# A change to a kernel

A Trainium2 kernel in raw Bass. Each change is traced through the code before it is run; then its result is given, and at the end why.

## The inputs

From the reference program:

~~~python
D_MODEL = 1024
BATCH = 1
SEQ = 1024
DEPTH = 1
DEC_BATCH = 8
DEC_SEQ = 8
PAST_LEN = 8192
PAGE_SIZE = 128
N_META = 16
H_A = 4
DK_A = 128
DV_A = 128
D_QK_A = H_A * DK_A
D_A = H_A * DV_A
D_QKV_A = 2 * D_QK_A + D_A
CONV_A = 4
H_B = 8
P_B = 64
D_B = H_B * P_B
G_B = 2
N_B = 128
D_XBC = D_B + 2 * G_B * N_B
CONV_B = 4
D_C = 512
CONV_C = 3
D_MIX = D_A + D_B + D_C
CHUNK = 64
PROJ_SPLITS = (D_QKV_A, D_A, H_A, H_A, D_XBC, D_B, H_B, D_C, D_C, D_C)
D_PROJ = D_QKV_A + D_A + 2 * H_A + D_XBC + D_B + H_B + 3 * D_C
N_EGROUPS = 4
EXP_PER_GROUP = 4
N_EXPERTS = N_EGROUPS * EXP_PER_GROUP
TOP_K = 2
D_FF_E = 256
EPS = 1e-6
kernel_name = "hymba_gdn_ssd_shortconv_hmoe_step"
~~~

The reference program's inputs, by name, type and shape:

~~~text
x_prompt: float32 [1, 1024, 1024]
x_sample: float32 [8, 8, 1024]
state_gdn: float32 [1, 8, 4, 128, 128]
state_gdn_conv: float32 [1, 8, 3, 1536]
state_ssd: float32 [1, 8, 8, 64, 128]
state_ssd_conv: float32 [1, 8, 3, 1024]
state_sconv: float32 [1, 8, 2, 512]
meta_tokens: float32 [16, 1024]
norm1_w: float32 [1, 1024]
w_in: float32 [1, 1024, 5136]
conv_a_w: float32 [1, 4, 1536]
a_log_a: float32 [1, 4]
dt_bias_a: float32 [1, 4]
onorm_a_w: float32 [1, 128]
conv_b_w: float32 [1, 4, 1024]
conv_b_b: float32 [1, 1024]
a_log_b: float32 [1, 8]
dt_bias_b: float32 [1, 8]
d_skip_b: float32 [1, 8]
onorm_b_w: float32 [1, 512]
conv_c_w: float32 [1, 3, 512]
w_out: float32 [1, 1536, 1024]
norm2_w: float32 [1, 1024]
w_router_g: float32 [1, 1024, 4]
w_router_e: float32 [1, 1024, 16]
w_gate: float32 [1, 16, 1024, 256]
w_up: float32 [1, 16, 1024, 256]
w_down: float32 [1, 16, 256, 1024]
final_norm_w: float32 [1024]
~~~

## The kernel

This version passes the check below. Parts that the changes do not touch are left out, as marked.

~~~python
from contextlib import ExitStack
import numpy as np
import concourse.bass as bass
from concourse import mybir
F32 = mybir.dt.float32
F32R = mybir.dt.float32r
ALU = mybir.AluOpType
ACT = mybir.ActivationFunctionType
AX = mybir.AxisListType
P = 128
D = 1024
KD = D // P
# ... lines 13 to 16 left out
T = TP + TS
NT, TW = 3, T // 3
HA, DK = 4, 128
HB, PB, GB, NB = 8, 64, 2, 128
CH = 104
NCH = TP // CH
W_A, W_C = 4, 3
NCONV, NZ, NC = 20, 8, 4
# ... lines 25 to 32 left out
NQKV = 3 * HA
# ... lines 34 to 54 left out
def take_lo(dve, dst, src, hi):
    return dve.tensor_tensor(dst, src, hi.bitcast(F32), ALU.subtract)
# ... lines 57 to 62 left out
class Gates:
# ... lines 64 to 109 left out
    def constants(self, dve):
        dve.memset(self.mask, 1.0).then_inc(self.set, 1)
        dve.wait_ge(self.set, 4)
        dve.memset(self.mask[:, 0:TP].rearrange("p (c t) -> p c t", t=CH)[:, :, 0:1], 0.0).then_inc(self.set, 1)
        dve.memset(samples(self.mask, TP, LSEQ, 0, 1), 0.0).then_inc(self.set, 1)
    def arithmetic_1(self, dve, ps_free):
# ... lines 116 to 121 left out
        dve.sem_inc(ps_free, 1)
# ... lines 123 to 132 left out
    def arithmetic_3(self, dve):
# ... lines 134 to 138 left out
        dve.scalar_tensor_tensor(y[gr, :], u[gr, :], -1.0, y[gr, :], ALU.add, ALU.subtract).then_inc(done, 1)
# ... lines 140 to 148 left out
    def arithmetic_6(self, dve):
# ... lines 150 to 154 left out
        dve.tensor_tensor(d[gr, :], d[gr, :], y[gr, :], ALU.subtract).then_inc(done, 1)
        dve.wait_ge(done, 11)
        dve.scalar_tensor_tensor(rows_c[gr, :], rows_c[gr, :], 0.0, d[gr, :], ALU.max, ALU.add).then_inc(done, 1)
    def arithmetic_7(self, dve):
# ... lines 159 to 166 left out
        for start, length in ((0, CH), (TP, LSEQ)):
# ... lines 168 to 170 left out
            dve.tensor_tensor(o, g[:, :, length - 1:length].to_broadcast(list(g.shape)), g,
                              ALU.subtract).then_inc(done, 1)
# ... lines 173 to 182 left out
def projection_phase(nc, io, hn, gates, q, kv, rows, ones, masks, xbc_dram, z_dram, yc_dram):
    with ExitStack() as stack:
# ... lines 185 to 211 left out
        x_loaded, w1_loaded = [m.sem(f"c_x{i}") for i in range(4)], m.sem("c_w1l")
# ... lines 213 to 232 left out
        with nc.Block() as block:
            @block.sync
            def _(sp):
                sp.dma_start(w1[:], io["norm1_w"]).then_inc(w1_loaded, 16)
                for i in range(4):
                    sp.dma_start(x[:, 2 * i:2 * i + 2, :], io["xT"][:, 2 * i:2 * i + 2, :]).then_inc(x_loaded[i], 16)
# ... lines 239 to 257 left out
            def _(pe):
# ... lines 259 to 296 left out
            def _(act):
                act.sem_inc(ps_free[0], 1)
                for h in range(2):
                    act.sem_inc(silu_done[h], 1)
                act.wait_ge(w1_loaded, 16)
                for k in range(KD):
                    act.wait_ge(x_loaded[k // 2], 16)
# ... lines 304 to 361 left out
            def _(pool):
                for h in range(2):
                    pool.sem_inc(out_free[h], 1)
                    pool.sem_inc(tail_done[h], 1)
                    pool.memset(raw[:, h, 0:HIST], 0.0).then_inc(hist_done[h], 1)
                pool.wait_ge(consts, 80)
                def send(dst, h, n):
                    pool.dma_start(dst.rearrange("a p t -> (a p) t"), out[:, h, :]).then_inc(out_sent[h], 16)
                    pool.wait_ge(out_sent[h], n)
                    pool.sem_inc(out_free[h], 1)
                for first, last in ((0, I_X), (I_X, I_Z)):
                    with pool.Fori(first, last) as i:
                        for h in range(2):
# ... lines 375 to 381 left out
                            if first == I_X:
                                pool.wait_ge(silu_done[h], i + 2)
                                send(xbc_dram[bass.ds(i * 2 + (h - NQKV), 1)], h, i * 16 + (1 - I_X) * 16)
# ... lines 385 to 409 left out
            def _(dve):
# ... lines 411 to 417 left out
                for h in range(2):
                    dve.sem_inc(conv_done[h], 1)
                    dve.sem_inc(raw_done[h], 1)
                dve.wait_ge(w1_loaded, 16)
                for k in range(KD):
                    dve.wait_ge(x_hi, k + 1)
                    dve.scalar_tensor_tensor(hn[1][:, k, :], x[:, k, :], w1[:, k:k + 1], hn[0][:, k, :].bitcast(F32),
                                             ALU.mult, ALU.subtract).then_inc(x_lo, 1)
# ... lines 426 to 436 left out
                dve.sem_inc(craw_done, 1)
                dve.sem_inc(yc_done, 1)
                dve.sem_inc(ctail_done, 1)
                def convolve(i, h):
# ... lines 441 to 446 left out
                    dve.sem_inc(ps_free[h], 1)
# ... lines 448 to 481 left out
                for h in range(2):
                    dve.wait_ge(conv_done[h], I_Z + 1)
                    dve.wait_ge(tail_done[h], I_Z + 1)
                    dve.sem_inc(z_done[h], 1)
                with dve.Fori(I_Z, I_C) as i:
                    for h in range(2):
# ... lines 488 to 493 left out
                        dve.sem_inc(ps_free[h], 1)
# ... lines 495 to 497 left out
                for b in range(3 * NC):
                    i, h = divmod(FIRST_C + b, 2)
                    c = b // 3
                    if b % 3 == 0:
# ... lines 502 to 506 left out
                        dve.sem_inc(ps_free[h], 1)
# ... lines 508 to 520 left out
                    if b % 3 == 1:
# ... lines 522 to 529 left out
                        dve.sem_inc(ps_free[h], 1)
# ... lines 531 to 537 left out
                    if b % 3 == 2:
# ... lines 539 to 551 left out
                        dve.sem_inc(ps_free[h], 1)
# ... lines 553 to 557 left out
    def __init__(self, m, name, names, before=()):
        self.sem, self.names, self.n, self.before = m.sem(name), names, len(names), list(before)
# ... lines 560 to 564 left out
def bc(col, n):
    return col.unsqueeze(2).to_broadcast([col.shape[0], col.shape[1], n])
R_G, R_SSD, R_Q, R_K, R_B, NROWS = 0, 4, 12, 16, 20, 24
class Columns:
    def __init__(self, m):
        self.a, self.b = m.sb("col_a", [CH, NCH + 1, 4, NR]), m.sb("col_b", [CH, NCH + 1, 2, NR])
        self.er, self.xd = m.sb("col_er", [CH, NCH + 1, NR]), m.sb("col_xd", [CH, NCH + 1, HB])
        self.root = m.sb("col_root", [CH, NCH + 1, HA])
    def of(self, c, n=CH):
        a, b = self.a[0:n, c], self.b[0:n, c]
        return dict(ssd=a[:, 1, HA:NR], sub=a[:, 2, 0:HA], add=a[:, 3, 0:HA], dt=b[:, 1, HA:NR],
                    kd=self.er[0:n, c, 0:HA], xd=self.xd[0:n, c], root=self.root[0:n, c])
# ... lines 577 to 584 left out
REC_POOL = ["q", "t", "qm", "tm", "d", "doff", "d16", "s", "sm"]
def recurrence_phase(nc, io, qkv, x, bcs, rows, columns, ahead, g_dram, masks, xbc_dram):
    L, HP, HPG = CH, HA // 2, HB // GB
    queries, keys, values = qkv
    rows_a, rows_b, rows_c = rows
    with ExitStack() as stack:
        m = Memory(nc, stack)
        p, v = Steps(m, "rc_pe", REC_PE, ["v"]), Steps(m, "rc_dve", REC_DVE)
        a = Steps(m, "rc_act", REC_ACT, ["s_exp", "t_exp", "d_exp"])
        q = Steps(m, "rc_pool", REC_POOL, ["s", "sm", "q", "t", "qm", "tm", "d", "doff", "d16"])
        decayed = m.sem("rc_decayed")
        gs_loaded, gg_loaded, eb_loaded = m.sem("rc_gs"), m.sem("rc_gg"), m.sem("rc_ebl")
        x_loaded, b_loaded, moved = m.sem("rc_xl"), m.sem("rc_bl"), m.sem("rc_moved")
        const_loaded = m.sem("rc_const")
        dve_set, rows_done, rows_sent = m.sem("rc_set"), m.sem("rc_rows"), m.sem("rc_sent")
        turned, cols_done, cols_exp = m.sem("rc_turned"), m.sem("rc_cols"), m.sem("rc_colexp")
        def sb(name, shape):
            return m.sb("rc_" + name, shape)
        heads = [L, HA, L]
        CB = 4
        eps = sb("eps", [64, 1])
        spare = sb("spare", [64, 3])
        neg16, neg_off, neg16_t = sb("neg16", [L, L]), sb("negoff", [L, L]), sb("neg16t", [L, L])
        gb, eb = sb("gb", [L, NROWS - R_SSD, L]), sb("eb", [P, R_B, L])
        dec_t, dec = sb("dect", [L, R_B - R_SSD, L]), sb("dec", [L, 2 * HA, L])
        kd, vb, rhs, drhs = (sb(n, [L, HA, DK]) for n in ("kd", "vb", "rhs", "drhs"))
        M16, mt, lm = sb("m16", heads), sb("mt", heads), sb("lm", heads)
        m2, m2t, m4, m4t, m8 = (sb(n, heads) for n in ("m2", "m2t", "m4", "m4t", "m8"))
        r0, r1, r2, r3 = (sb(n, heads) for n in ("r0", "r1", "r2", "r3"))
        y, yt, y2, y2t, y4 = m2, m2t, m4, m4t, m8
        vv, z1, z2 = r0, r1, r2
        qkt, qg, kg = sb("qkt", heads), sb("qg", [P, HA, L]), sb("kg", [P, HA, L])
        w, S, S1 = sb("w", [L, HA, DK]), sb("s", [P, HA, DK]), sb("s1", [P, HA, DK])
        bt, xdt, xdd = sb("bt", [L, GB, NB]), sb("xdt", [L, HB, PB]), sb("xdd", [L, HB, PB])
        cbt, egs, yst = sb("cbt", [L, HB, L]), sb("egs", [P, 4, L]), sb("yst", [P, 4, L])
        SS, SS1, skip = sb("ss", [P, HB, PB]), sb("ss1", [P, HB, PB]), sb("skip", [P, 4])
        ps = m.ps("rc_ps", [P, 8, 512])
        bank = [ps[:, i, :] for i in range(8)]
        X, Y, Z = (5, 0), (6, 1), (7, 2)
        K, V, KK, QK = bank[1], bank[2], bank[3], bank[4]
        def sq_(b, n=HP):
            return b[0:L, 0:n * L].rearrange("p (h t) -> p h t", h=n)
        def wide(b, n=HP):
            return b[0:L, 0:n * DK].rearrange("p (h t) -> p h t", h=n)
        def tall(b):
            return b[:, 0:HP * L].rearrange("p (h t) -> p h t", h=HP)
        kk_ps = sq_(KK, HA)
        xt_ps = KK[0:L, :].rearrange("p (h t) -> p h t", t=PB)
        cb_ps = QK[0:L, 0:GB * L].rearrange("p (g t) -> p g t", g=GB)
        bt_ps = QK[0:L, GB * L:GB * (L + NB)].rearrange("p (g s) -> p g s", g=GB)
        sy_ps = KK[:, 0:4 * L].rearrange("p (n t) -> p n t", n=4)
        ys_ps = bank[Y[0]][:, 0:4 * L].rearrange("p (n t) -> p n t", n=4)
        full, ident, neg_t, neg = masks[:, 0, :], masks[0:L, 0, 0:L], masks[0:L, 1, 0:L], masks[0:L, 2, 0:L]
        same16 = masks[0:L, 3, 0:L]
        dec_s, dec_q, dec_k = dec_t[:, 0:HB], dec_t[:, HB:HB + HA], dec_t[:, HB + HA:]
        gb_s, gb_q, gb_k, gb_b = gb[:, 0:HB], gb[:, HB:HB + HA], gb[:, HB + HA:HB + 2 * HA], gb[:, HB + 2 * HA:]
        dec_16, dec_off = dec[:, 0:HA], dec[:, HA:]
        def pair(g):
            return slice(g * HP, (g + 1) * HP)
        def over(mask, n):
            return mask.unsqueeze(1).to_broadcast([L, n, L])
        def tokens(ap, c):
            return ap[:, :, c * CH:(c + 1) * CH]
        def waiter(eng):
            def wait(steps, c, name):
                if c >= 0:
                    eng.wait_ge(steps.sem, steps.at(c, name))
            return wait
        block = stack.enter_context(nc.Block())
        @block.sync
        def _(sp):
            wait = waiter(sp)
            def load_gs(c):
                wait(q, c - 1, "s")
                sp.dma_start(gb_s, g_dram[R_SSD:R_Q, c * CH:(c + 1) * CH].partition_broadcast(L)
                             ).then_inc(gs_loaded, 16)
            def load_gg(c):
                wait(q, c - 1, "d")
                sp.dma_start(gb[:, HB:], g_dram[R_Q:, c * CH:(c + 1) * CH].partition_broadcast(L)
                             ).then_inc(gg_loaded, 16)
            def load_eb(c):
                wait(v, c - 1, "sy_state")
                if c:
                    sp.wait_ge(decayed, 2 * c)
                cut = slice(c * CH, (c + 1) * CH)
                sp.dma_start(eb[:], g_dram[0:R_B, cut].partition_broadcast(P)).then_inc(eb_loaded, 16)
# ... lines 671 to 680 stand in the diff
            sp.dma_start(g_dram[R_Q:R_K], rows_b[96:96 + HA, :]).then_inc(rows_sent, 16)
# ... lines 682 to 687 stand in the diff
                load_eb(c)
                if c == 3:
                    sp.dma_start(ahead.gb[:], g_dram[:, TP:T].partition_broadcast(P)).then_inc(ahead.gb_loaded, 16)
            wait(v, NCH - 1, "s1")
            sp.dma_start(io["new_gdn_p"], S[:]).then_inc(moved, 16)
            sp.dma_start(io["new_ssd_p"], SS[:]).then_inc(moved, 16)
            sp.wait_ge(moved, 32)
        @block.gpsimd
        def _(pool):
            wait = waiter(pool)
            def gdn_tables(c):
                col = columns.of(c)
                wait(v, c - 1, "lm")
                wait(v, c - 1, "qkt")
                pool.wait_ge(gg_loaded, 16 * (c + 1))
                pool.tensor_tensor(dec_q, gb_q, bc(col["sub"], L), ALU.subtract).then_inc(q.sem, 1)
                pool.tensor_tensor(dec_k, gb_k, bc(col["sub"], L), ALU.subtract).then_inc(q.sem, 1)
                wait(q, c, "q")
# ... lines 706 to 711 stand in the diff
                pool.tensor_tensor(dec_16, dec_16, over(neg16[:], HA), ALU.add).then_inc(q.sem, 1)
            def ssd_tables(c):
                wait(v, c - 1, "cbt")
                pool.wait_ge(gs_loaded, 16 * (c + 1))
                pool.tensor_tensor(dec_s, gb_s, bc(columns.of(c)["ssd"], L), ALU.subtract).then_inc(q.sem, 1)
                wait(q, c, "s")
                pool.tensor_tensor(dec_s, dec_s, over(neg_t, HB), ALU.add).then_inc(q.sem, 1)
            pool.wait_ge(dve_set, 12)
            pool.wait_ge(cols_done, 1)
            def decay(c):
                wait(a, c, "eb_g")
                wait(v, c - 1, "s1")
                wait(v, c - 1, "ss")
                pool.tensor_tensor(S1[:], S[:], eb[:, R_G:R_SSD, L - 1:L].to_broadcast([P, HA, DK]), ALU.mult
                                   ).then_inc(decayed, 1)
                pool.tensor_tensor(SS1[:], SS[:], eb[:, R_SSD:R_Q, L - 1:L].to_broadcast([P, HB, PB]), ALU.mult
                                   ).then_inc(decayed, 1)
            ssd_tables(0)
            gdn_tables(0)
            pool.wait_ge(dve_set, 3)
            for c in range(1, NCH):
                gdn_tables(c)
                ssd_tables(c)
                decay(c - 1)
            decay(NCH - 1)
        @block.scalar
        def _(act):
            wait = waiter(act)
            def copy(dst, src):
                act.copy(dst, src).then_inc(a.sem, 1)
            def take(name, dst, bank_of, c, g):
                wait(p, c, f"{name}{g}")
                copy(dst[:, pair(g), :], sq_(bank[bank_of[g]]))
            def exp(dst):
                act.activation(dst, dst, ACT.Exp).then_inc(a.sem, 1)
            def gdn_exp(c):
                wait(q, c, "tm")
                exp(dec_t[:, HB:])
                wait(q, c, "d16")
                exp(dec[:])
            def ssd_exp(c):
                wait(q, c, "sm")
                exp(dec_s)
            def eb_exp(c):
                act.wait_ge(eb_loaded, 48 * (c + 1))
                exp(eb[:, R_Q:])
                exp(eb[:, R_G:R_Q, L - 1:L])
                exp(egs[:])
            def scaled(dst, src, col):
                for h in range(HA):
                    ins = act.activation(dst[:, h, :], src[:, h, :], ACT.Copy, scale=col[:, h:h + 1])
                ins.then_inc(a.sem, 1)
            act.wait_ge(dve_set, 12)
            for c in range(NCH + 1):
                n = CH if c < NCH else TS
                act.wait_ge(turned, c + 1)
                at = bank[c % CB][0:n, :].rearrange("p (r c) -> p r c", c=32)
                act.copy(columns.a[0:n, c], at[:, 0:4, 0:NR])
                act.copy(columns.b[0:n, c], at[:, 5:10:4, 0:NR]).then_inc(cols_done, 1)
            act.wait_ge(cols_done, NCH + 1)
            act.activation(columns.root[:], columns.a[:, :, 0, 0:HA], ACT.Ln).then_inc(cols_exp, 1)
            act.wait_ge(cols_exp, 1)
            act.activation(columns.er[:], columns.b[:, :, 0, :], ACT.Exp).then_inc(cols_exp, 1)
            act.activation(columns.root[:], columns.root[:], ACT.Exp, scale=-0.5).then_inc(cols_exp, 1)
            act.wait_ge(cols_exp, 3)
            ssd_exp(0)
            gdn_exp(0)
            for c in range(NCH):
                col = columns.of(c)
                wait(p, c, "v")
                wait(v, c - 1, "rhs")
                scaled(vb, wide(V, HA), col["root"])
                wait(p, c, "k")
                scaled(kd, wide(K, HA), col["kd"])
                take("m2_", m2, (Y[0], X[1]), c, 0)
                take("m2_", m2, (Y[0], X[1]), c, 1)
                eb_exp(c)
                for g in range(2):
                    take("m4_", m4, Y, c, g)
                wait(p, c, "btcb")
                copy(bt[:], bt_ps)
                for g in range(2):
                    take("m8_", m8, Y, c, g)
                for g in range(2):
                    take("y", y, Z, c, g)
                if c + 1 < NCH:
                    gdn_exp(c + 1)
                else:
                    copy(spare[:, 0:1], eps[:])
                    copy(spare[:, 1:2], eps[:])
                for g in range(2):
                    take("y2_", y2, Y, c, g)
                    take("y2t", y2t, Z, c, g)
                wait(p, c, "ds_rhs")
                copy(drhs[:], wide(KK, HA))
                for g in range(2):
                    take("y4_", y4, Y, c, g)
                if c + 1 < NCH:
                    ssd_exp(c + 1)
                else:
                    copy(spare[:, 2:3], eps[:])
                for g in range(2):
                    wait(p, c, f"o{g}")
                    copy(tokens(queries[:, pair(g)], c), tall(bank[X[g]]))
        @block.vector
        def _(dve):
            wait = waiter(dve)
            def tt_(dst, x, z, op):
                dve.tensor_tensor(dst, x, z, op).then_inc(v.sem, 1)
            q0, q1, q2, q3 = (slice(a, a + HA) for a in (0, 32, 64, 96))
            dve.scalar_tensor_tensor(rows_a[q3, :], rows_b[q2, :], -0.5, rows_c[q2, :], ALU.mult, ALU.add).then_inc(rows_done, 1)
            dve.scalar_tensor_tensor(rows_a[q2, :], rows_b[q2, :], 0.5, rows_c[q2, :], ALU.mult, ALU.add).then_inc(rows_done, 1)
            dve.scalar_tensor_tensor(rows_b[q3, :], rows_b[q3, :], -0.5, rows_c[q3, :], ALU.mult, ALU.add).then_inc(rows_done, 1)
            dve.scalar_tensor_tensor(rows_b[q1, :], rows_b[q0, :], -0.5, rows_c[q0, :], ALU.mult, ALU.add).then_inc(rows_done, 1)
            dve.wait_ge(rows_done, 4)
            dve.sem_inc(rows_done, 1)
            dve.memset(eps[:], DK * EPS).then_inc(dve_set, 1)
            dve.memset(S[:], 0.0).then_inc(dve_set, 1)
            dve.memset(SS[:], 0.0).then_inc(dve_set, 1)
            dve.memset(columns.a[:, NCH], 1.0).then_inc(dve_set, 1)
            dve.memset(columns.b[:, NCH], 0.0).then_inc(dve_set, 1)
            dve.tensor_scalar(neg16[:], same16, -NEG, NEG, ALU.mult, ALU.add).then_inc(dve_set, 1)
            dve.tensor_scalar(neg_off[:], same16, NEG, None, ALU.mult).then_inc(dve_set, 1)
            dve.wait_ge(dve_set, 7)
            dve.tensor_tensor(neg16_t[:], neg16[:], neg_t, ALU.add).then_inc(dve_set, 1)
            dve.tensor_tensor(neg_off[:], neg_off[:], neg, ALU.add).then_inc(dve_set, 1)
            dve.wait_ge(dve_set, 9)
            dve.tensor_tensor(neg16[:], neg16[:], neg, ALU.add).then_inc(dve_set, 1)
            dve.scalar_tensor_tensor(neg16_t[:], ident, NEG, neg16_t[:], ALU.mult, ALU.add).then_inc(dve_set, 1)
            dve.wait_ge(dve_set, 11)
            dve.sem_inc(dve_set, 1)
            dve.wait_ge(cols_exp, 2)
            dve.tensor_tensor(columns.xd[:], columns.b[:, :, 1, HA:NR], columns.er[:, :, HA:NR], ALU.mult
                              ).then_inc(dve_set, 1)
            dve.wait_ge(dve_set, 13)
# ... lines 847 to 854 stand in the diff
                def take(name, dst, bank_of, g, view=sq_):
                    wait(p, c, f"{name}{g}")
                    dve.tensor_copy(dst[:, pair(g), :], view(bank[bank_of[g]])).then_inc(v.sem, 1)
                def minus(dst, table, hs):
                    dve.scalar_tensor_tensor(dst[:, hs, :], kk_ps[:, hs, :], -1.0, table[:, hs, :], ALU.mult,
                                             ALU.mult).then_inc(v.sem, 1)
                wait(a, c, "d_exp")
                wait(p, c, "kk")
                for g in range(2):
                    minus(M16, dec_16, pair(g))
                    minus(mt, dec_k, pair(g))
                minus(lm, dec_off, slice(0, HA))
                take("m2t", m2t, (Z[0], X[0]), 0)
                take("m2t", m2t, (Z[0], X[0]), 1)
                for g in range(2):
                    tt_(r0[:, pair(g), :], mt[:, pair(g), :], over(ident, HP), ALU.add)
                wait(p, c, "qk")
                tt_(qkt[:], sq_(QK, HA), dec_q, ALU.mult)
                for g in range(2):
                    take("m4t", m4t, Z, g)
                    add("r1_", r1, X, r0, g)
                wait(a, c, "eb_g")
                tt_(kg[:], tokens(keys, c), eb[:, R_K:R_B], ALU.mult)
                wait(p, c, "xt")
                tt_(xdt[:], xt_ps, bc(col["dt"], PB), ALU.mult)
                tt_(xdd[:], xt_ps, bc(col["xd"], PB), ALU.mult)
                for g in range(2):
                    add("r2_", r2, Z, r1, g)
                for g in range(2):
                    add("r3_", r3, X, r2, g)
                wait(p, c, "btcb")
                wait(a, c, "s_exp")
                for g in range(GB):
                    hs = slice(g * HPG, (g + 1) * HPG)
                    ins = dve.tensor_tensor(cbt[:, hs, :], cb_ps[:, g:g + 1, :].to_broadcast([L, HPG, L]),
                                            dec_s[:, hs, :], ALU.mult)
                ins.then_inc(v.sem, 1)
                wait(p, c, "ks")
                wait(a, c, "vb")
                tt_(rhs[:], vb[:], wide(K, HA), ALU.subtract)
                for g in range(2):
                    take("yt", yt, X, g)
                    tt_(vv[:, pair(g), :], sq_(bank[X[g]]), over(ident, HP), ALU.add)
                tt_(qg[:], tokens(queries, c), eb[:, R_Q:R_K], ALU.mult)
                wait(p, c, "sy_state")
                wait(a, c, "egs")
                tt_(yst[:], ys_ps, egs[:], ALU.mult)
                wait(p, c, "sy")
                for n in range(4):
                    xn = x[:, n:n + 1, c * CH:(c + 1) * CH]
                    ins = dve.scalar_tensor_tensor(xn, xn, skip[:, n:n + 1], sy_ps[:, n:n + 1, :], ALU.mult, ALU.add)
                ins.then_inc(v.sem, 1)
                wait(v, c, "sy")
                tt_(tokens(x, c), tokens(x, c), yst[:], ALU.add)
                for g in range(2):
                    add("z1_", z1, X, vv, g)
                wait(p, c, "sds")
                dve.wait_ge(decayed, 2 * c + 2)
                tt_(SS[:], QK.rearrange("p (h t) -> p h t", t=PB), SS1[:], ALU.add)
                for g in range(2):
                    add("z2_", z2, Z, z1, g)
                for g in range(2):
                    take("w", w, Y, g, wide)
                for g in range(2):
                    wait(p, c, f"ds{g}")
                    tt_(S[:, pair(g), :], (KK, QK)[g][:, 0:HP * DK].rearrange("p (h t) -> p h t", h=HP),
                        S1[:, pair(g), :], ALU.add)
        @block.tensor
        def _(pe):
            wait = waiter(pe)
            def products(dst, lhs, rhs_, hs, first=True, last=True):
                for j, h in enumerate(hs):
                    mm = pe.matmul(dst[:, j, :], lhs[:, h, :], rhs_[:, h, :], start=first, stop=last)
                return mm
            def turn(dst, src, n):
                for h in range(n):
                    mm = pe.transpose(dst[:, h, :], src[:, h, :], full)
                mm.then_inc(p.sem, 1)
            def prod(b, lhs, rhs_, g, view=sq_):
                products(view(bank[b]), lhs, rhs_, range(g * HP, (g + 1) * HP)).then_inc(p.sem, 1)
            pe.wait_ge(rows_done, 5)
            for c in range(NCH + 1):
                n, lo = (CH, c * CH) if c < NCH else (TS, TP)
                if c >= CB:
                    pe.wait_ge(cols_done, c - CB + 1)
                for i, row in enumerate(rows):
                    mm = pe.transpose(bank[c % CB][0:n, i * P:(i + 1) * P], row[:, lo:lo + n], full)
                mm.then_inc(turned, 1)
            pe.wait_ge(cols_done, NCH + 1)
            turn(wide(V, HA), tokens(values, 0), HA)
            pe.wait_ge(dve_set, 3)
            pe.wait_ge(x_loaded, 16)
            pe.wait_ge(b_loaded, 16)
# ... lines 948 to 953 stand in the diff
                turn(wide(K, HA), kc, HA)
                wait(v, c - 1, "s1")
                products(sq_(QK, HA), kc, qc, all_heads).then_inc(p.sem, 1)
                for g, (b, bt_) in enumerate(((Y[0], Z[0]), (X[1], X[0]))):
                    wait(v, c, f"mt{g}")
                    if g == 1:
                        wait(a, c - 1, "o1")
                    prod(b, mt, M16, g)
                    prod(bt_, M16, mt, g)
                wait(v, c, "lm")
                for n in range(4):
                    mm = pe.transpose(KK[0:L, n * P:(n + 1) * P], x[:, n, c * CH:(c + 1) * CH], full)
                mm.then_inc(p.sem, 1)
                wait(v, c, "m2t1")
                wait(a, c, "m2_1")
                for g in range(2):
                    prod(Y[g], m2t, m2, g)
                    prod(Z[g], m2, m2t, g)
                    wait(v, c, f"r0_{g}")
                    prod(X[g], m2, r0, g)
                wait(v, c, "qkt")
                for g in range(GB):
                    pe.transpose(bt_ps[:, g, :], bcc[:, g, :], full)
                for g in range(GB):
                    mm = pe.matmul(cb_ps[:, g, :], bcc[:, g, :], bcc[:, GB + g, :], start=True, stop=True)
                mm.then_inc(p.sem, 1)
                for g in range(2):
                    wait(a, c, f"m4_{g}")
                    wait(v, c, f"r1_{g}")
                    prod(Y[g], m4t, m4, g)
                    prod(Z[g], m4, r1, g)
                wait(v, c, "kg")
                wait(a, c, "m8_1")
                products(wide(K, HA), kg, S, all_heads).then_inc(p.sem, 1)
                for g in range(2):
                    wait(v, c, f"r2_{g}")
                    prod(X[g], m8, r2, g)
                for g in range(2):
                    wait(v, c, f"r3_{g}")
                    prod(Z[g], r3, lm, g)
                    prod(X[g], lm, r3, g)
                for n in range(4):
                    mm = pe.matmul(ys_ps[:, n, :], SS[:, 2 * n:2 * n + 2, :].rearrange("p h t -> p (h t)"),
                                   bcc[:, GB + n // 2, :], start=True, stop=True)
                mm.then_inc(p.sem, 1)
                wait(v, c, "cbt")
                for h in range(HB):
                    half = slice((h % 2) * PB, (h % 2 + 1) * PB)
                    mm = pe.matmul(sy_ps[half, h // 2, :], xdt[:, h, :], cbt[:, h, :], start=True, stop=True)
                mm.then_inc(p.sem, 1)
                W = HPG * PB
                wait(a, c, "bt")
                for g in range(GB):
                    mm = pe.matmul(QK[:, g * W:(g + 1) * W], bt[:, g, :],
                                   xdd[:, g * HPG:(g + 1) * HPG, :].rearrange("p h t -> p (h t)"), start=True, stop=True)
                mm.then_inc(p.sem, 1)
                for g in range(2):
                    wait(a, c, f"y{g}")
                    wait(v, c, f"yt{g}")
                    wait(v, c, ("sy_state", "rhs")[g])
                    prod(Y[g], yt, y, g)
                    prod(Z[g], y, yt, g)
                wait(v, c, "sy")
                products(wide(KK, HA), r3, rhs, all_heads).then_inc(p.sem, 1)
                for g in range(2):
                    wait(a, c, f"y2t{g}")
                    wait(v, c, f"vv{g}")
                    prod(Y[g], y2t, y2, g)
                    prod(X[g], y2, vv, g)
                for g in range(2):
                    wait(a, c, f"y4_{g}")
                    wait(v, c, f"z1_{g}")
                    prod(Z[g], y4, z1, g)
                o = [tall(bank[X[g]]) for g in range(2)]
                wait(v, c, "qg")
                for h in range(HA):
                    pe.matmul(o[h // HP][:, h % HP, :], S[:, h, :], qg[:, h, :], start=(h % HP == 0), stop=False)
                wait(a, c, "rhs")
                for g in range(2):
                    wait(v, c, f"z2_{g}")
# ... lines 1034 to 1055 left out
def sampled_phase(nc, io, qkv, x, bcs, columns, ahead, masks):
    L, HPG = TS, HB // GB
    queries, keys, values = qkv
    W = HPG * PB
    with ExitStack() as stack:
# ... lines 1061 to 1086 left out
        col = columns.of(NCH, TS)
# ... lines 1088 to 1100 left out
        def over(mask, n):
            return mask.unsqueeze(1).to_broadcast([L, n, L])
# ... lines 1103 to 1108 left out
        def _(sp):
# ... lines 1110 to 1123 left out
        def _(pool):
# ... lines 1125 to 1127 left out
            pool.tensor_copy(bst[:], sampled(bcs[:, 0:GB])).then_inc(q.sem, 1)
            pool.tensor_copy(xst[:], sampled(x)).then_inc(q.sem, 1)
        @block.scalar
        def _(act):
# ... lines 1132 to 1154 left out
        def _(dve):
# ... lines 1156 to 1166 left out
            tt_(dec[:], bc(col["add"], L), gb[0:L, R_B:], ALU.subtract)
            wait(v, "sub_b")
            tt_(dec[:], dec[:], over(neg, HA), ALU.add)
            tt_(dec_k, gb[0:L, R_K:R_B], bc(col["sub"], L), ALU.subtract)
            tt_(dec_q, gb[0:L, R_Q:R_K], bc(col["sub"], L), ALU.subtract)
            tt_(dec_s, gb[0:L, R_SSD:R_Q], bc(col["ssd"], L), ALU.subtract)
            wait(v, "sub_k")
            dve.wait_ge(neg_set, 1)
            tt_(dec_k, dec_k, over(neg_k[:], HA), ALU.add)
            wait(v, "sub_s")
            tt_(dec_t[:, 0:NR], dec_t[:, 0:NR], over(neg_t, NR), ALU.add)
# ... lines 1178 to 1186 left out
            tt_(r0[:], mt[:], over(ident, HA), ALU.add)
            wait(p, "v")
            tt_(vb[:], wide(2), bc(col["root"], DK), ALU.mult)
# ... lines 1190 to 1192 left out
            tt_(kd[:], wide(1), bc(col["kd"], DK), ALU.mult)
# ... lines 1194 to 1196 left out
            tt_(xdt[:], xt_ps, bc(col["dt"], PB), ALU.mult)
            tt_(xdd[:], xt_ps, bc(col["xd"], PB), ALU.mult)
# ... lines 1199 to 1207 left out
            tt_(rhs[:], vb[:], wide(0), ALU.subtract)
# ... lines 1209 to 1211 left out
            dve.tensor_copy(by_seq[:, 0:GB], seqs(sampled(bcs[:, GB:]))).then_inc(v.sem, 1)
# ... lines 1213 to 1228 left out
            tt_(yst[:], xt_of(1), bc(eg[:], PB), ALU.mult)
# ... lines 1230 to 1254 left out
            for g in range(GB):
                for half in range(2):
                    wait(p, f"sds{g}_{half}")
# ... lines 1258 to 1263 left out
        def _(pe):
# ... lines 1265 to 1299 left out
            for g in range(GB):
                mm = pe.matmul(cb_ps[:, g, :], bst[:, g, :], bcs[:, GB + g, TP:T], start=True, stop=True)
# ... lines 1302 to 1363 left out
SPARES = 4
NTILE = -(-T // P)
# ... lines 1366 to 1372 left out
def mix_phase(nc, io, q, x, z_dram, yc_dram, masks, ones, lg, h2_dram, x2_dram):
    LAND = 3
    with ExitStack() as stack:
# ... lines 1376 to 1401 left out
        def _(sp):
# ... lines 1403 to 1435 left out
        def _(pool):
# ... lines 1437 to 1449 left out
        def _(act):
# ... lines 1451 to 1514 left out
        def _(dve):
# ... lines 1516 to 1588 left out
        def _(pe):
# ... lines 1590 to 1663 left out
def expert_phase(nc, io, ex, lg, idx_in, idx_out, slot_w, tab, masks, ones, h2_dram, x2_dram):
    R, YB, IN_FLIGHT = NBLK, 3, 3
    NT9, NK = NTILE, TOPK * NTILE
    with ExitStack() as stack:
# ... lines 1668 to 1685 left out
        w_loaded, out_sent, x_loaded = m.sem("f_wl"), m.sem("f_sent"), [m.sem(f"f_l{t}") for t in range(NTILE)]
# ... lines 1687 to 1722 left out
        def _(sp):
# ... lines 1724 to 1750 left out
            for t in range(NTILE):
                n = tile_rows(t)
                sp.dma_start(x[t][0:n, :], x2_dram[t * P:t * P + n, :]).then_inc(x_loaded[t], 16)
            for t in range(NTILE):
                n = tile_rows(t)
                sp.wait_ge(x_loaded[t], 16)
# ... lines 1757 to 1760 left out
        def _(pool):
# ... lines 1762 to 1794 left out
        def _(pe):
# ... lines 1796 to 1861 left out
        def _(act):
# ... lines 1863 to 1924 left out
            for t in range(NTILE):
                n = tile_rows(t)
                act.wait_ge(x_loaded[t], 16)
# ... lines 1928 to 1933 left out
        def _(dve):
            def split_win(r, g):
# ... lines 1936 to 1938 left out
                dve.tensor_tensor(win_r[1][:, r % 2, ks, :], landed(win, here)[:, ks, :],
                                  win_r[0][:, r % 2, ks, :].bitcast(F32), ALU.subtract).then_inc(win_lo, 1)
            def take_x(r):
                for g in range(2):
                    dve.wait_ge(ht_hi, 2 * r + g + 1)
                    dve.tensor_tensor(ht[1][:, r % 2, 4 * g:4 * g + 4, :], ps_t[:, g, :].rearrange("p (k c) -> p k c", k=4),
                                      ht[0][:, r % 2, 4 * g:4 * g + 4, :].bitcast(F32), ALU.subtract).then_inc(ht_lo, 1)
# ... lines 1946 to 1959 left out
            dve.tensor_tensor(e[:], lg[:, :, 0:NG], wide(mx[:], NG), ALU.subtract).then_inc(ready, 1)
# ... lines 1961 to 1980 left out
            dve.tensor_tensor(ls[:], ls[:], wide(mx[:], EPG), ALU.subtract).then_inc(ready, 1)
# ... lines 1982 to 2006 left out
            dve.tensor_tensor(off[:], incl[:].rearrange("p e t -> p t e"), by_tile, ALU.subtract)
# ... lines 2008 to 2018 left out
            link(dve.tensor_tensor(base[:], ended[:], n_blocks[:], ALU.subtract))
# ... lines 2020 to 2026 left out
            dve.tensor_tensor(hi_hot[:], ge[:, :, 0:NBLK], ge[:, :, 1:NBLK + 1], ALU.subtract).then_inc(dve_s, 1)
# ... lines 2028 to 2076 left out
            for r in range(R):
# ... lines 2078 to 2086 left out
                if r < R:
                    dve.wait_ge(at_hi, r + 1)
                    dve.tensor_tensor(at[1][:, r % 2], ps_a[:, r % 2, 0:FF].rearrange("p (f c) -> p f c", f=2),
                                      at[0][:, r % 2].bitcast(F32), ALU.subtract).then_inc(at_lo, 1)
                if r + 1 < R:
                    split_win(r + 1, 1)
                if r < R:
                    here = dve.value_load(tab[0:1, T_HERE, r:r + 1], min_val=0, max_val=1)
                    dve.wait_ge(wdn_hi, r + 1)
                    dve.tensor_tensor(wdn_r[1][:, r % 2], landed(wdn, here), wdn_r[0][:, r % 2].bitcast(F32),
                                      ALU.subtract).then_inc(wdn_lo, 1)
            dve.wait_ge(w_loaded, 16)
            for t in range(NTILE):
# ... lines 2100 to 2103 left out
                dve.wait_ge(x_loaded[t], 16)
                dve.scalar_tensor_tensor(x[t][0:n, :], x[t][0:n, :], q[0:n, t:t + 1], wf[0:n, :], ALU.mult,
                                         ALU.mult).then_inc(done, 1)
def program(nc, io):
# ... lines 2108 to 2110 left out
    xbc_dram, x2_dram, h2_dram = dram("xbc_rows", NCONV - NQKV, P, T), dram("x2_rows", T + SPARES * P, D), dram("h2_rows", T, D)
    with ExitStack() as stack:
# ... lines 2113 to 2115 left out
        with ExitStack() as mixers:
            q = mixers.enter_context(nc.sbuf_tensor("q", [P, HA, T], F32, side="right"))
            with ExitStack() as inner:
# ... lines 2119 to 2122 left out
                with ExitStack() as first:
                    hn = [Memory(nc, first).sb(f"hn_{i}", [P, KD, T], F32R) for i in ("hi", "lo")]
                    gates = Gates(io, Memory(nc, first), hn, rows, g_dram)
                    projection_phase(nc, io, hn, gates, q, kv, rows, ones, masks, xbc_dram, z_dram, yc_dram)
                x = mixers.enter_context(nc.sbuf_tensor("x", [P, 4, T], F32, side="right"))
                bcs = mi.sb("bcs", [P, 4, T])
                columns = Columns(mi)
                ahead = Ahead(mi)
                recurrence_phase(nc, io, (q, k, v), x, bcs, rows, columns, ahead, g_dram, masks, xbc_dram)
                sampled_phase(nc, io, (q, k, v), x, bcs, columns, ahead, masks)
# ... lines 2133 to 2165 left out
def lay_out(x):
# ... lines 2167 to 2182 left out
    def columns(v):
# ... lines 2184 to 2189 left out
    taps[:, 12:, W_A] = columns(f("conv_b_b")[0])
    io = {
        "xT": tokens.T.reshape(KD, P, T).transpose(1, 0, 2),
        "masks": mask_constants(),
        "norm1_w": columns(f("norm1_w")[0]), "norm2_w": columns(f("norm2_w")[0]),
# ... lines 2195 to 2201 left out
        "d_skip": columns(np.repeat(f("d_skip_b")[0], PB)),
        "onorm_a": columns(f("onorm_a_w")[0]), "onorm_b": columns(f("onorm_b_w")[0]),
# ... lines 2204 to 2236 left out
~~~

## The check

Each version is built for the chip and then run in the instruction-level simulator with its race detector on. The run must end, and the outputs must be finite and agree with the reference within bounds. A version can fail by a data race, a semaphore race, a deadlock, NaN or inf, wrong values, a read of memory that it has not written, or a refusal by the build. The simulator fills memory that was never written with NaN and refuses most reads of bytes that still belong to an earlier tile. The race detector takes semaphore waits and drains, with what follows from them, as order. Queue order serves between TensorE's matmuls and transposes, except in the row-tile case below; on another engine it does not order a compute instruction's write after an earlier compute instruction's read, whatever the distance. It also counts as data races, when nothing orders them, two engines on one PSUM bank and 32-partition quadrant, reads included; two matmuls from different row tiles of one tiling mode into one bank and quadrant; and two Pool instructions in which different Q7 cores both read or both write the same 16 partitions, the cores being counted from each operand's start partition. A wait on an engine's compute instruction covers its earlier compute instructions. Most reads of SBUF or PSUM bytes last written under another tensor's name are refused, padding included.

## Change 1, to the kernel above

~~~diff
--- before.py
+++ after.py
@@ -671,10 +671,10 @@
                 for half in range(2):
                     sp.dma_start(egs[half * PB:(half + 1) * PB], g_dram[R_SSD + half:R_Q:2, cut].partition_broadcast(PB)
                                  ).then_inc(eb_loaded, 16)
-            sp.dma_start(x[:], xbc_dram[0:4].rearrange("b p t -> p b t")).then_inc(x_loaded, 16)
-            sp.dma_start(bcs[:], xbc_dram[4:8].rearrange("b p t -> p b t")).then_inc(b_loaded, 16)
+            load_gs(0)
+            sp.dma_start(x[:, :, 0:CH], xbc_dram[0:4, :, 0:CH].rearrange("b p t -> p b t")).then_inc(x_loaded, 16)
+            sp.dma_start(bcs[:, :, 0:CH], xbc_dram[4:8, :, 0:CH].rearrange("b p t -> p b t")).then_inc(b_loaded, 16)
             sp.dma_start(skip[:], io["d_skip"]).then_inc(const_loaded, 16)
-            load_gs(0)
             sp.wait_ge(rows_done, 5)
             sp.dma_start(g_dram[R_K:R_B], rows_a[96:96 + HA, :]).then_inc(rows_sent, 16)
             sp.dma_start(g_dram[R_B:], rows_a[64:64 + HA, :]).then_inc(rows_sent, 16)
@@ -682,6 +682,10 @@
             sp.wait_ge(rows_sent, 48)
             load_gg(0)
             load_eb(0)
+            sp.wait_ge(x_loaded, 16)
+            sp.wait_ge(b_loaded, 16)
+            sp.dma_start(x[:, :, CH:], xbc_dram[0:4, :, CH:].rearrange("b p t -> p b t")).then_inc(x_loaded, 16)
+            sp.dma_start(bcs[:, :, CH:], xbc_dram[4:8, :, CH:].rearrange("b p t -> p b t")).then_inc(b_loaded, 16)
             for c in range(1, NCH):
                 load_gg(c)
                 load_gs(c)
@@ -706,6 +710,12 @@
                 pool.tensor_tensor(dec_q, dec_q, over(neg_t, HA), ALU.add).then_inc(q.sem, 1)
                 wait(q, c, "t")
                 pool.tensor_tensor(dec_k, dec_k, over(neg16_t[:], HA), ALU.add).then_inc(q.sem, 1)
+                if c == 0:
+                    wait(q, c, "tm")
+                    pool.wait_ge(rows_done, 8)
+                    for _ in range(3):
+                        pool.sem_inc(q.sem, 1)
+                    return
                 pool.tensor_tensor(dec_16, bc(col["add"], L), gb_b, ALU.subtract).then_inc(q.sem, 1)
                 wait(q, c, "d")
                 pool.tensor_tensor(dec_off, dec_16, over(neg_off[:], HA), ALU.add).then_inc(q.sem, 1)
@@ -847,8 +857,17 @@
             dve.wait_ge(const_loaded, 16)
             dve.wait_ge(b_loaded, 16)
             dve.wait_ge(x_loaded, 16)
+            dve.wait_ge(cols_done, 1)
+            dve.wait_ge(gg_loaded, 16)
+            dve.tensor_tensor(dec_16, bc(columns.of(0)["add"], L), gb_b, ALU.subtract).then_inc(rows_done, 1)
+            dve.wait_ge(rows_done, 6)
+            dve.tensor_tensor(dec_off, dec_16, over(neg_off[:], HA), ALU.add).then_inc(rows_done, 1)
+            dve.tensor_tensor(dec_16, dec_16, over(neg16[:], HA), ALU.add).then_inc(rows_done, 1)
             for c in range(NCH):
                 col = columns.of(c)
+                if c == 1:
+                    dve.wait_ge(b_loaded, 32)
+                    dve.wait_ge(x_loaded, 32)
                 def add(name, dst, bank_of, other, g):
                     wait(p, c, f"{name}{g}")
                     tt_(dst[:, pair(g), :], sq_(bank[bank_of[g]]), other[:, pair(g), :], ALU.add)
@@ -948,6 +967,9 @@
             for c in range(NCH):
                 kc, qc, bcc = tokens(keys, c), tokens(queries, c), tokens(bcs, c)
                 all_heads = range(HA)
+                if c == 1:
+                    pe.wait_ge(x_loaded, 32)
+                    pe.wait_ge(b_loaded, 32)
                 wait(v, c - 1, "s0")
                 products(kk_ps, kc, kc, all_heads).then_inc(p.sem, 1)
                 wait(v, c - 1, "w1")
~~~

### Trace

1. Hunks in order.
 - SP start: `load_gs(0)` moves ahead of the x and bcs loads. Those loads shrink to columns 0:CH (CH=104), still +16 on `x_loaded` and `b_loaded`.
 - SP after `load_eb(0)`: two waits for 16, then DMAs of columns CH: into x and bcs, taking both semaphores to 32.
 - Pool `gdn_tables`, c==0: the three `dec_16`/`dec_off` instructions are replaced by waits and three `sem_inc(q.sem)`.
 - DVE prologue: waits on `cols_done` 1 and `gg_loaded` 16, then the three table instructions, raising `rows_done` to 6, 7 and 8.
 - DVE and PE loops: at c==1, waits for 32 on both load semaphores.

2. Moved `load_gs(0)`. Its inner `wait(q, -1, "s")` is skipped because c<0. The removed position had no wait between it and the x and bcs loads, so its DRAM source rows are no less ready than before. `gs_loaded` still gets 16 first, and Pool waits `16 * (c + 1)`=16. Closed.

3. Can a wait on `x_loaded` pass too early? The first DMA supplies 16. SP executes `sp.wait_ge(x_loaded, 16)` before it issues the second DMA, so the first DMA's engine increments are all in. The Trainium skill's page on DMA warns that two DMAs in flight sharing one semaphore can fill each other's count; here they are never in flight together. The value 16 means the first part has landed and 32 means the second has. The same holds for `b_loaded`. PE or DVE may execute its wait for 16 while increments 17 to 32 arrive, but the count only grows and nothing clears it.

4. Does chunk 0 read past column 103? PE reads `x[:, n, c * CH:(c + 1) * CH]`=0:104 and `bcc = tokens(bcs, 0)`=0:104. DVE reads and writes `x[:, n:n + 1, 0:104]` and `tokens(x, 0)`. All of that landed with the 16 that both engines await. At c=1 (104:208) both engines first await 32, and a middle chunk or the last is covered by the same waits. The sampled columns TP:T lie in CH: and are read in the next phase, after this block and after those waits. ACT and Pool in this phase touch neither x nor bcs.

5. Can the second x DMA collide with chunk 0's work? It writes columns from 104 on in each of the four blocks; DVE writes 0:104. The rows interleave in address but the bytes are disjoint. An existing access of this kind shows that interleaved slices are compared by bytes: ACT writes `tokens(queries[...], c)` at the end of a chunk, while PE's next `qc` product waits only on DVE's `s1`. The DMA's source in `xbc_dram` is only read here. Closed.

6. DMA shapes. Both sides are [128, 4, 104] or [128, 4, T-104], with a contiguous last dim and partitions in dim 0 on the SBUF side. The descriptor count is small: 512 runs over 16 engines, 32 each.

7. `q.sem` by hand at chunk 0. The order is s, sm, q, t, qm, tm, d, doff, d16. `ssd_tables(0)` gives 1 and 2; q and t give 3 and 4; qm and tm give 5 and 6. The new code waits for `tm` (6), then for `rows_done` 8, then increments to 7, 8 and 9. Nothing of Pool's is outstanding when those sequencer increments run, so they cannot overtake a table instruction. Chunk 1 starts at 10, unchanged.

8. Consumers of those steps. `load_gg(1)` waits for `d`=7 and overwrites `gb[:, HB:]`. By then Pool has seen `rows_done` 8, so DVE's read of `gb_b` (increment 6) is finished, and Pool's own reads of `gb_q` and `gb_k` finished before `tm`. ACT's `exp(dec[:])` waits for `d16`=9, which follows DVE's writes through Pool. DVE's `minus(M16, dec_16, ...)` waits for `d_exp`. Pool's chunk 1 write of `dec_16` follows `wait(v, 0, "lm")`, which is after all chunk 0 uses of `dec`.

9. `rows_done`. Four instructions and one `sem_inc` make 5, which SP and PE await. The new instructions come much later on the same engine: 6 alone, then 7 and 8. DVE's wait for 6 can only be met by the first one. Pool's wait for 8 needs all of them. No ambiguity.

10. Operands of the new DVE work. `columns.of(0)["add"]` is [104, 4], broadcast to [104, 4, 104]; ACT wrote it before `cols_done` 1, whose incrementing copy follows the a copy. `gb_b` is the last four rows of gb, loaded under `gg_loaded` 16. `neg_off` and `neg16` were finished by `dve.wait_ge(dve_set, 11)`. All operands are SBUF, float32 and start at partition 0, so the page on VectorE's same-quadrant rule for two SBUF inputs is met. No tensor grows.

11. Write hazards within the trio. `dec_off` reads `dec_16` after the wait for 6. The last instruction, `dve.tensor_tensor(dec_16, dec_16, over(neg16[:], HA), ALU.add)`, reads the value from increment 6 (awaited), but it writes bytes that the `dec_off` instruction before it reads, with no wait between them. Is that a race? The stated rule does not let queue order serve for a write after a read. Yet the Pool lines before the change run contiguously as `dec_off` from `dec_16`, then `dec_16` in place, also without a wait, and that version is race-free under this check. The in-place instruction re-reads exactly the bytes it overwrites, with the same partitions and pattern. The new form is that pair on DVE; nothing printed makes DVE's order weaker than Pool's. The doubt remains open to a degree.

12. Deadlock? DVE now waits for `gg_loaded` 16. SP issues it after `rows_done` 5 and `rows_sent` 48, neither of which needs Pool or the DVE loop. `cols_done` 1 comes from ACT after PE's first turn, which needs `rows_done` 5. Pool waits for DVE at 8. DVE needs `cols_exp` 2 from ACT, and ACT issues that before `ssd_exp(0)` and `gdn_exp(0)`, the first ACT waits on Pool. SP's new waits need only its own first DMAs. No cycle.

13. Values. The same three fp32 operations with the same operands run on DVE instead of Pool, so the chunk 0 tables match within rounding.

14. Weighing. Counts, data coverage and wait order all close. The riskiest new access is the in-place `dec_16` write after `dec_off` reads it. The RAW part is closed by `dve.wait_ge(rows_done, 6)`, and the write-after-read part rests on the identical pair in the passing Pool code. A pass is expected; a data race there is the main alternative.

Verdict before the run: it passes the check (chance of passing: 77 in 100).

### Result

The version passed the check.

## Why change 1 passed

A near version failed with a semaphore race:

~~~text
SemaphoreRace: PE (I-3518) waits for semaphore $163 rc_xl >= 16, which can be met by SP (I-1696) (incremented it to 16) and also by SP (I-1708) (incremented it to 32): on hardware the wait may pass after either.
~~~

From that version to this one:

~~~diff
--- before.py
+++ after.py
@@ -683,4 +683,6 @@
             load_gg(0)
             load_eb(0)
+            sp.wait_ge(x_loaded, 16)
+            sp.wait_ge(b_loaded, 16)
             sp.dma_start(x[:, :, CH:], xbc_dram[0:4, :, CH:].rearrange("b p t -> p b t")).then_inc(x_loaded, 16)
             sp.dma_start(bcs[:, :, CH:], xbc_dram[4:8, :, CH:].rearrange("b p t -> p b t")).then_inc(b_loaded, 16)
~~~

The easiest place to break was the reuse of `x_loaded` and `b_loaded` for two DMAs each. PE, before its loop, and DVE both wait for 16, meaning that the columns 0:CH have landed. The second DMA adds 16 more to the same semaphore.

The near version lacks only SP's two lines. Its message says that PE's wait for `rc_xl >= 16` "can be met by SP (I-1696) (incremented it to 16) and also by SP (I-1708) (incremented it to 32)". These are likely the 0:CH load and the CH: load of x.

With `sp.wait_ge(x_loaded, 16)` and `sp.wait_ge(b_loaded, 16)` ahead of the second loads, no second increment can start before the first DMA is complete. So 16 has one meaning, and 32, awaited at `c == 1`, has another.

The deciding rule comes from the message. The Trainium skill's DMA page gives the hardware ground: a DMA's engines finish independently, so two DMAs in flight on one semaphore can fill each other's count. For `b_loaded` alone, the failure was not run.

The trace in hindsight. The forecast was right. Step 3 decided it, with the near version's very hazard and the two SP waits that close it.

Step 9 is thin: it closes the waits for `rows_done` 5 with "come much later on the same engine" and does not name the order. DVE waits for 4 with `dve.wait_ge(rows_done, 4)` and makes the fifth increment itself before it reaches the new instructions, so theirs are ordered after the five that the waits count. They are also ordered after the waits themselves, by `dve.wait_ge(gg_loaded, 16)`, which follows SP's wait for 5, and by `dve.wait_ge(cols_done, 1)`, which follows PE's.

Step 11 left open the last `dec_16` write after `dec_off` reads it, resting on the passing code. The run settles that the checker accepts it; it settles nothing about the chip.

To carry over. When one load is split into two DMAs on one semaphore, check that the second is issued only after a wait for the first's full count, or only after every wait for the lower count has passed; otherwise a wait for the lower count can be met by either.
